# A change to a kernel

A Trainium2 kernel in Tile. Each change is traced through the code before it is run; then its result is given, and at the end why.

## The inputs

From the reference program:

~~~python
D_MODEL = 1024
BATCH = 1
SEQ = 1024
DEPTH = 1
HEAD_DIM = 64
NA_HEADS = 8
NB_HEADS = 8
NB_KV_HEADS = 2
GRID_W = 64
NA_KH_MAX = 8
NA_KW = 16
WIN = 128
BLOCK = 128
ROPE_THETA = 10000.0
D_FF = 2816
EPS = 1e-6
WIDTH_A = NA_HEADS * HEAD_DIM
WIDTH_BQ = NB_HEADS * HEAD_DIM
WIDTH_BKV = NB_KV_HEADS * HEAD_DIM
D_IN = 3 * WIDTH_A + WIDTH_BQ + 2 * WIDTH_BKV + 2 * D_MODEL
SPLITS = (WIDTH_A, 2 * WIDTH_A, 3 * WIDTH_A,
          3 * WIDTH_A + WIDTH_BQ,
          3 * WIDTH_A + WIDTH_BQ + WIDTH_BKV,
          3 * WIDTH_A + WIDTH_BQ + 2 * WIDTH_BKV,
          3 * WIDTH_A + WIDTH_BQ + 2 * WIDTH_BKV + D_MODEL)
kernel_name = "hybrid_natten_swa_gated_macaron"
_drawn_inputs = setup_inputs
def setup_inputs(seed: int = 0) -> dict:
    key = jax.random.key(seed)
    ks = jax.random.split(key, 20)
    f32 = jnp.float32
    def w(k, shape, fan_in):
        return jax.random.normal(k, shape, f32) * (fan_in ** -0.5)
    def gain(k, shape):
        return 1.0 + 0.02 * jax.random.normal(k, shape, f32)
    return {
        "x": jax.random.normal(ks[0], (BATCH, SEQ, D_MODEL), f32),
        "ffn1_norm": gain(ks[1], (DEPTH, D_MODEL)),
        "ffn1_w_gate": w(ks[2], (DEPTH, D_MODEL, D_FF), D_MODEL),
        "ffn1_w_up": w(ks[3], (DEPTH, D_MODEL, D_FF), D_MODEL),
        "ffn1_w_down": w(ks[4], (DEPTH, D_FF, D_MODEL), D_FF),
        "mix_norm": gain(ks[5], (DEPTH, D_MODEL)),
        "w_in": w(ks[6], (DEPTH, D_MODEL, D_IN), D_MODEL),
        "na_rpb": 0.1 * jax.random.normal(ks[7], (DEPTH, NA_HEADS, 2 * NA_KH_MAX - 1, 2 * NA_KW - 1), f32),
        "sink_logit": 0.5 * jax.random.normal(ks[8], (DEPTH, NB_HEADS), f32),
        "w_branch_a": w(ks[9], (DEPTH, WIDTH_A, D_MODEL), WIDTH_A),
        "w_branch_b": w(ks[10], (DEPTH, WIDTH_BQ, D_MODEL), WIDTH_BQ),
        "w_out": w(ks[11], (DEPTH, D_MODEL, D_MODEL), D_MODEL),
        "ffn2_norm": gain(ks[12], (DEPTH, D_MODEL)),
        "ffn2_w_gate": w(ks[13], (DEPTH, D_MODEL, D_FF), D_MODEL),
        "ffn2_w_up": w(ks[14], (DEPTH, D_MODEL, D_FF), D_MODEL),
        "ffn2_w_down": w(ks[15], (DEPTH, D_FF, D_MODEL), D_FF),
        "final_norm": gain(ks[16], (D_MODEL,)),
    }
def setup_inputs(seed=0):
    import zlib
    import numpy as np
    out = dict(_drawn_inputs(seed))
    spreads = {}
    factors = {'ffn1_norm': 6.131,
     'mix_norm': 8.0,
     'na_rpb': 7.705,
     'sink_logit': 8.0,
     'ffn2_norm': 7.302,
     'final_norm': 2.86}
    for name, (base, spread) in spreads.items():
        noise = np.random.default_rng([zlib.crc32(name.encode()), seed]).standard_normal(out[name].shape)
        drawn = base * np.exp(spread * noise) if base else spread * noise
        out[name] = __import__('jax').numpy.asarray(drawn.astype(out[name].dtype))
    for name, factor in factors.items():
        out[name] = (out[name] * factor).astype(out[name].dtype)
    return out
~~~

## The kernel

This version passes the check below. Parts that the changes do not touch are left out, as marked.

~~~python
from contextlib import ExitStack
import numpy as np
import concourse.bass as bass
import concourse.tile as tile
from concourse import mybir
from concourse.masks import make_identity
from concourse._compat import with_exitstack
F32 = mybir.dt.float32
F32R = mybir.dt.float32r
AF = mybir.ActivationFunctionType
ALU = mybir.AluOpType
P = 128
T = 1024
D = 1024
NC8 = D // P
NTT = T // P
FF = 2816
NF = FF // P
HD = 64
GW = 64
ROWS = T // GW
NEG = -1.0e30
BIG = 1.0e38
EPS = 1e-6
QA, KA, VA, QB, KVB, GA, GB = 0, 512, 1024, 1536, 2048, 2304, 3328
def f32v(ap):
    return ap.bitcast(F32)
@with_exitstack
def trunk_kernel(ctx, tc, x, n1, wg1, wu1, wd1, nm, win, rpb, sink, wa, wb, wo,
# ... lines 30 to 33 left out
    const = ctx.enter_context(tc.tile_pool(name="const", bufs=1))
    main = ctx.enter_context(tc.tile_pool(name="main", bufs=1))
    ps = ctx.enter_context(tc.tile_pool(name="ps", bufs=4, space=bass.MemoryType.PSUM))
    dram = ctx.enter_context(tc.tile_pool(name="dram", bufs=1, space=bass.MemoryType.DRAM))
    uid = [0]
    def nm_(s):
        uid[0] += 1
        return f"{s}_{uid[0]}"
    ident = const.tile([P, P], F32, name="ident")
    make_identity(nc, ident)
    nhalf = const.tile([P, 1], F32, name="nhalf")
    nc.gpsimd.memset(nhalf, -0.5)
    ar = {}
    fa = main.tile([P, 4096], F32, name="fa")
    fx = {}
    def new_fx(k, dt=F32):
        fx[k] = main.tile([P, 1024], dt, tag=f"fx{k}", bufs=1, name=nm_("fx"))
        return fx[k]
    def new_ar(g, dt=F32R):
        ar[g] = main.tile([P, 4, 1024], dt, tag=f"ar{g}", bufs=1, name=nm_("ar"))
        return ar[g]
    def slot(k):
        return ar[k // 4][:, k % 4, :]
    def bank(tag):
        return ps.tile([P, 512], F32, tag=tag, name=nm_(tag))
    def raw4():
        return main.tile([P, 1024], F32, tag="raw", bufs=4, name=nm_("raw"))
    def xs4():
        return main.tile([P, 1024], F32, tag="xs", bufs=2, name=nm_("xs"))
    def ws4():
        return main.tile([P, 1024], F32R, tag="ws", bufs=8, name=nm_("ws"))
    def split(dst_hi, dst_lo, src, eng=None):
        nc.scalar.copy(dst_hi, src)
        (eng or nc.vector).tensor_tensor(dst_lo, src, f32v(dst_hi), op=ALU.subtract)
    def load_split(h, l, src_ap, a, b, r=None, eng=None):
        n = a * b
        r = raw4() if r is None else r
        nc.sync.dma_start(r[:, :n].rearrange("p (a b) -> p a b", a=a), src_ap)
        split(h[:, :n], l[:, :n], r[:, :n], eng)
        return (h[:, :n].rearrange("p (a b) -> p a b", a=a), l[:, :n].rearrange("p (a b) -> p a b", a=a))
    def w_cols(w, c0, n=P):
        return w[:, c0:c0 + n].rearrange("(c p) f -> p c f", p=P)
    def load_w(w, c0, r=None, eng=None):
        return load_split(ws4(), ws4(), w_cols(w, c0), w.shape[0] // P, P, r, eng)
    def load_gain(g):
        gb = const.tile([P, 1152], F32, tag="gain", bufs=1, name=nm_("gain"))
        nc.sync.dma_start(gb[:, :D], g.partition_broadcast(P))
        return gb[:, :D]
    def normed(h, gb, xs=None, parts=1):
        xs = xs4() if xs is None else xs
        w = D // parts
        cols = [slice(i * w, (i + 1) * w) for i in range(parts)]
        st = const.tile([P, 4], F32, tag="st", bufs=4, name=nm_("st"))
# ... lines 87 to 90 left out
        nc.vector.tensor_scalar(st[:, 0:1], st[:, 0:1], 1.0 / D, EPS, op0=ALU.mult, op1=ALU.add)
        nc.gpsimd.tensor_tensor(st[:, 2:3], st[:, 0:1], nhalf, op=ALU.pow)
        for c in cols:
            nc.vector.scalar_tensor_tensor(out=xs[:, c], in0=h[:, c], scalar=st[:, 2:3], in1=gb[:, c],
                                           op0=ALU.mult, op1=ALU.mult)
        return xs
    def turned(xs):
        pts = []
        for half in range(2):
            pt = bank("d")
            for c in range(4):
                nc.tensor.transpose(pt[:, c * P:(c + 1) * P], xs[:, (half * 4 + c) * P:(half * 4 + c + 1) * P], ident)
            pts.append(pt.rearrange("p (c t) -> p c t", c=4))
        return pts
    def mm3(banks, first, last, lhs, rhs, **kw):
        for b, r in zip(banks, rhs):
            nc.tensor.matmul(b, lhs[0], r[0], start=first, stop=False, **kw)
        for b, r in zip(banks, rhs):
            nc.tensor.matmul(b, lhs[0], r[1], start=False, stop=False, **kw)
        for b, r in zip(banks, rhs):
            nc.tensor.matmul(b, lhs[1], r[0], start=False, stop=last, **kw)
    def drain(gen, n=1 << 30):
        for _ in range(n):
            if next(gen, gen) is gen:
                return
    def res(t):
        return fx[t] if t < 4 else fa[:, (t - 4) * 1024:(t - 3) * 1024]
    def transition(pre, gain, turn_tile, post, halves=1):
        h, xs = {}, {}
        n = NTT // halves
        for base in range(0, NTT, n):
            for t in (base, base + 1):
                h[t] = pre(t)
            xs[base] = normed(h.pop(base), gain)
            yield
            for t in range(base, base + n):
                if t + 2 < base + n:
                    h[t + 2] = pre(t + 2)
                if t + 1 < base + n:
                    xs[t + 1] = normed(h.pop(t + 1), gain)
                turn_tile(t, xs.pop(t))
                if t:
                    post(t - 1)
                yield
        post(NTT - 1)
    B11, B21, T2, T1, B22, T3, T4 = range(7)
    def rhs(o):
        return [ar[o][:, k:k + 2, :].rearrange("p a (b t) -> p (a b) t", b=2) for k in (0, 2)]
    kept = []
    def to_strassen(t, xs):
        pa, pb = turned(xs)
        tt = t % 4
        cols = slice(tt * P, (tt + 1) * P)
        def put(o, src, eng=None):
            h, l = rhs(o)
            split(h[:, :, cols], l[:, :, cols], src, eng)
        x11 = res(tt)[:, :512].rearrange("p (c t) -> p c t", c=4)
        x21 = res(tt)[:, 512:].rearrange("p (c t) -> p c t", c=4)
        if t < 4:
            put(B11, pa)
            put(B21, pb)
            nc.scalar.copy(x11, pa)
            nc.scalar.copy(x21, pb)
            return
        t1 = res(t)[:, :512].rearrange("p (c t) -> p c t", c=4)
        t2 = res(t)[:, 512:].rearrange("p (c t) -> p c t", c=4)
        x12_x22 = xs4()
        x12, x22 = [x12_x22[:, k:k + 512].rearrange("p (c t) -> p c t", c=4) for k in (0, 512)]
        nc.scalar.copy(x12, pa)
        nc.scalar.copy(x22, pb)
        if kept:
            nc.gpsimd.dma_start(kept[0][t - 4], x12_x22[:, :512])
        nc.vector.tensor_tensor(t1, pa, x11, op=ALU.subtract)
        nc.vector.tensor_tensor(t2, pb, t1, op=ALU.subtract)
        nc.gpsimd.tensor_tensor(x11, x22, x12, op=ALU.subtract)
        nc.gpsimd.tensor_tensor(x21, x21, t2, op=ALU.subtract)
        put(T2, t2)
        put(B22, pb)
        put(T1, t1, nc.gpsimd)
    def strassen_rest():
        for o, k in ((T3, 0), (T4, 512)):
            h, l = rhs(o)
            for tt in range(4):
                cols = slice(tt * P, (tt + 1) * P)
                split(h[:, :, cols], l[:, :, cols], res(tt)[:, k:k + 512].rearrange("p (c t) -> p c t", c=4))
    NP = NF // 2
    PRODUCTS = ("P1", "P2", "P5", "P6", "P7", "P3", "P4")
    RIGHT = dict(P1=B11, P2=B21, P6=T2, P5=T1, P7=T3, P3=B22, P4=T4)
    def products(src, n, after, at_end, extra, ring, scaled=lambda i, m, half: False):
        seq = [(i, p, m) for i in range(n) for p in PRODUCTS for m in range(2)]
        raws, lhs, snap, bks = {}, {}, {}, {}
        nraw, nsn = [0], [0]
        def raw_slot():
            r = nraw[0] % (4 + len(extra))
            nraw[0] += 1
            return res(extra[r - 4]) if r >= 4 else raw4()
        def sn():
            k = ring[nsn[0] % len(ring)]
            nsn[0] += 1
            return res(k // 2)[:, k % 2 * 512:k % 2 * 512 + 512]
        def load(i, m, half):
            r = raws[i, m, half] = raw_slot()
            nc.sync.dma_start(r.rearrange("p (c f) -> p c f", f=P), src(i, m, half))
            if scaled(i, m, half):
                nc.gpsimd.tensor_scalar_mul(r, r, 0.125)
        def prep(q):
            if q >= len(seq):
                return
            i, p, m = seq[q]
            for half in range(2):
                if (i, m, half) not in raws:
# ... lines 202 to 205 left out
            if p == "P5":
                s1 = main.tile([P, 512], F32, tag="s1", bufs=1, name=nm_("s1"))
                nc.vector.tensor_tensor(s1, a21, a22, op=ALU.add)
            elif p == "P3":
                nc.vector.tensor_tensor(a12, a12, a11, op=ALU.subtract)
            w = ws4()
            split(w[:, :512], w[:, 512:], dict(P1=a11, P2=a12, P5=s1, P6=a11, P7=a21, P3=a12, P4=a22)[p])
            if p == "P5":
                nc.vector.tensor_tensor(a21, a11, a21, op=ALU.subtract)
                nc.vector.tensor_tensor(a11, s1, a11, op=ALU.subtract)
            lhs[q] = w
        def multiply(q):
            i, p, m = seq[q]
            w = lhs.pop(q)
            h, l = rhs(RIGHT[p])
            if p in ("P1", "P6", "P7", "P4"):
                if p == "P1":
                    bks["W", m] = bank("g")
                b = bks["W", m]
            elif p == "P2":
                b = bks["X", m] = bank("g" if i == 0 else "d")
            else:
                if p == "P5":
                    bks["Y", m] = bank("d")
                b = bks["Y", m]
            for c in range(4):
                cs = slice(c * P, (c + 1) * P)
                mm3([b], c == 0 and p in ("P1", "P2", "P5"), c == 3, (w[:, cs], w[:, 512:][:, cs]),
                    [(h[:, c, :], l[:, c, :])], skip_group_check=True)
                yield
        done = [0]
        def prep_until(n):
            while done[0] < min(n, len(seq)):
                prep(done[0])
                done[0] += 1
        def run():
            for q in range(len(seq)):
                prep_until(q + 1 if q < 4 else q + 8)
                yield from multiply(q)
                after(*seq[q], bks, snap, sn)
                at_end(len(seq) - 1 - q)
        return load, prep_until, run()
    def behind(prods, first, start=-1):
        load, prep_until, run = prods
        def post(t):
            if t >= first:
                drain(run, 4)
            if t == start:
                prep_until(4)
            elif t >= 5:
                prep_until(2 * t - 4)
        return post
    def hidden(wg, wu, at_end):
        def put(i, p, src):
            nc.gpsimd.dma_start(hid[PRODUCTS.index(p), i], src)
# ... lines 261 to 299 left out
    def pair_slots(s):
        return slot(s), slot(s + 1)
    def load_pair(dst, src, eng=None):
        r = raw4()
        nc.sync.dma_start(r, src)
        split(dst[0], dst[1], r, eng)
    SOURCE = dict(P1="B11", P2="B21", P5="B11", P6="B11", P3="B22", P7="B12", P4="B21")
    class Down:
        ORDER = ("P1", "P2", "P5", "P6", "P3", "P7", "P4")
        def __init__(self, n, w, scale, place, left=None, dram=None, loads={}, ring=(22, 24, 26), shift=0):
            self.n, self.w, self.scale, self.place, self.left, self.dram, self.loads = n, w, scale, place, left, dram, loads
            self.seq = [(k, p) for k in self.ORDER for p in range(n)]
            self.dk = [k for k in self.ORDER if k in dram]
            self.nd = (n + 1) // 2
            self.raw, self.nraw, self.done, self.ent, self.tiles, self.loaded = {}, 0, 0, {}, {}, {}
            self.TAIL = min(n, 5)
            self.ring, self.shift, self.RING = ring, shift, 4 + len(ring)
            self.W = self.Y = None
        def blocks(self, name, p, n=1):
            g, k = self.place[name][p]
            while n > 1 and self.place[name][p + n - 1] != (g, k + n - 1):
                n -= 1
            if g not in self.tiles:
                t = xs4() if isinstance(g, str) else new_ar(g, F32).rearrange("p a f -> p (a f)")
                self.tiles[g] = t.rearrange("p (c f) -> p c f", f=512)
            return self.tiles[g][:, k:k + n, :]
        def load_blocks(self, name, n=None):
            p = self.loaded.get(name, 0)
            n = self.n if n is None else min(self.n, p + n)
            while p < n:
                dst = self.blocks(name, p, min(2, n - p))
                r0 = p + (self.n if name[1] == "2" else 0)
                c0 = 512 if name[2] == "2" else 0
                k = dst.shape[1]
                nc.sync.dma_start(dst, self.w[r0 * P:(r0 + k) * P, c0:c0 + 512].rearrange("(c p) f -> p c f", p=P))
                p += k
            self.loaded[name] = n
        def load_left(self, upto):
            while self.nraw <= min(upto, len(self.dk) * self.nd - 1):
                k, a = divmod(self.nraw, self.nd)
                n = min(2, self.n - 2 * a)
                r = self.raw[self.nraw] = raw4()[:, :n * 512].rearrange("p (c f) -> p c f", f=512)
                nc.sync.dma_start(r, self.dram[self.dk[k]][2 * a:2 * a + n].rearrange("c p f -> p c f"))
                self.nraw += 1
        def prep(self, e):
            k, p = self.seq[e]
            if k in self.dram:
                d = self.dk.index(k) * self.nd + p // 2
                self.load_left(d + 3)
                left = self.raw[d][:, p % 2, :]
            else:
                left = self.left(k, p)
            b11, b12, b21, b22 = [self.blocks(n, p)[:, 0, :] if n in self.loaded else None for n in ("B11", "B12", "B21", "B22")]
            if k == "P5":
                nc.vector.tensor_tensor(b11, b12, b11, op=ALU.subtract)
            elif k == "P6":
                nc.vector.tensor_tensor(b11, b22, b11, op=ALU.subtract)
                nc.gpsimd.tensor_tensor(b12, b22, b12, op=ALU.subtract)
            elif k == "P3":
                nc.gpsimd.tensor_tensor(b21, b21, b11, op=ALU.subtract)
            i = (e + self.shift) % self.RING
            s, t = (ws4(), ws4()) if i < 4 else pair_slots(self.ring[i - 4])
            split(s[:, :512], s[:, 512:], left)
            split(t[:, :512], t[:, 512:], dict(B11=b11, B12=b12, B21=b21, B22=b22)[SOURCE[k]])
            self.ent[e] = s, t
        def prep_until(self, n):
            while self.done < min(n, len(self.seq)):
                self.prep(self.done)
                self.done += 1
        def at_end(self, n):
            if n == 10:
                self.load_blocks("B11")
            elif n == 7:
                self.load_left(2)
            elif n in (6, 4, 2, 0):
                if n == 2:
                    self.load_blocks("B21")
                self.prep_until(4 - n // 2)
        def multiply(self, e, j):
            k, p = self.seq[e]
            s, t = self.ent[e]
            b = (self.W if k in ("P1", "P6", "P7", "P4") else self.Y)[j]
            js = slice(j * P, (j + 1) * P)
            mm3([b], p == 0 and k in ("P1", "P2", "P5"), p == self.n - 1, (s[:, js], s[:, 512:][:, js]),
                [(t[:, :512], t[:, 512:])], skip_group_check=True)
        def evict(self, k, j):
            w = k in ("P1", "P6", "P7", "P4")
            t = j + (4 if k in ("P5", "P7", "P4") else 0)
            n = 1 if k in ("P5", "P6", "P7", "P3") else 0
            sl = res(t)[:, n * 512:(n + 1) * 512]
            nc.vector.scalar_tensor_tensor(out=sl, in0=(self.W if w else self.Y)[j], scalar=self.scale, in1=sl,
                                           op0=ALU.mult, op1=ALU.add)
        def run(self):
            for e in range(len(self.seq) - self.TAIL):
                k, p = self.seq[e]
                if p == 0 and k == "P1":
                    self.W = [bank("g") for _ in range(4)]
                elif p == 0 and k in ("P2", "P5"):
                    self.Y = [bank("d") for _ in range(4)]
                for f in self.loads.get(e, ()):
                    f(self)
                self.prep_until(e + self.RING)
                for j in range(4):
                    self.multiply(e, j)
                if p == self.n - 1:
                    for j in range(4):
                        self.evict(k, j)
                if k in ("P7", "P4"):
                    yield e
        def tail(self, j):
            for e in range(len(self.seq) - self.TAIL, len(self.seq)):
                self.multiply(e, j)
            self.evict("P4", j)
        def into(self, tr, prods):
            first, last, done = 5 * self.n, len(self.seq) - self.RING, 0
            for e in self.run():
                for g in {first: (0, 1), last: (2, 3, 4, 6)}.get(e, ()):
                    if ar[g].dtype != F32R:
                        new_ar(g)
                if done < 5 and (self.n < 5 or (e - first) % 2 == 1):
                    next(tr)
                    done += 1
                if e >= last:
                    prods[1](min(8, 2 * (e - last + 1)))
            drain(tr)
    def down_ffn(wd, src):
        place = {n: [divmod(h0 + p, 8) for p in range(NP)] for n, h0 in (("B11", 0), ("B22", NP), ("B12", NP + 7), ("B21", 2 * NP + 7))}
        place["B22"][7:] = [(f"xs{k // 2}", k % 2) for k in range(4)]
        loads = {}
        for t in range(NTT):
            loads.setdefault(2 + t, []).append(lambda d, t=t: nc.sync.dma_start(res(t), src[t * P:(t + 1) * P, :]))
        for name, e0 in (("B12", 8), ("B22", 19)):
            for a in range((NP + 1) // 2):
                loads.setdefault(e0 + a, []).append(lambda d, name=name: d.load_blocks(name, 2))
        return Down(NP, wd, 0.5, place, dram={k: hid[i] for i, k in enumerate(PRODUCTS)}, loads=loads)
    hid = dram.tile([len(PRODUCTS), NP, P, 512], F32, name="hid")
    for t in range(4):
        new_fx(t)
    for g in range(7):
        new_ar(g)
    down = down_ffn(wd1[0], x2)
    hg = hidden(wg1[0], wu1[0], down.at_end)
    def load_x(t):
        nc.sync.dma_start(res(t), x2[t * P:(t + 1) * P, :])
    gain = load_gain(n1[0])
    load_x(0)
    for t in range(1, 4):
        load_x(t)
    for m in range(2):
        hg[0](0, m, 0)
    for t in range(4, NTT):
        load_x(t)
    for m in range(2):
        hg[0](0, m, 1)
    drain(transition(res, gain, to_strassen, behind(hg, 3, 2)))
    strassen_rest()
    drain(hg[2])
    h_d = dram.tile([T, D], F32, name="h_d")
    z_d = dram.tile([GA, T], F32, name="z_d")
    zr_d = dram.tile([5, P, T], F32, name="zr_d")
    g_d = dram.tile([2 * D, T], F32, name="g_d")
    u_d = dram.tile([4, P, 512], F32, name="u_d")
    y_d = dram.tile([D, T], F32, name="y_d")
    e_d = dram.tile([8, 8, 31, 24], F32, name="e_d")
    kept.append(u_d)
    gain = load_gain(nm[0])
    mix = {}
    groups = [[(12, 13), (14, 15)], [(16, 17), (0, 1)], [(4, 5), (8, 9)], [(2, 3), (6, 7)], [(10, 11), (18, 19)]]
    NG = len(groups)
    gates = [dc for dc in [*range(8, 16), *range(8)] if 18 + dc not in sum((p for g in groups for p in g), ())]
    def store_z(i, p, m, bks, snap, sn):
        a, b = groups[i][m]
        def view(bank, ch):
            return bank.rearrange("p (r b w) -> p b r w", r=8, w=8) if ch < 12 else bank
        def shaped(c, ch):
            return c.rearrange("p (b r w) -> p b r w", r=8, w=8) if ch < 12 else c
        def put(ch, n, c):
            if ch < 12:
                dst = z_d[ch * P:(ch + 1) * P, :].rearrange("p (b r w) -> p b r w", b=NTT, w=8)[:, :, 8 * n:8 * n + 8, :]
                nc.gpsimd.dma_start(dst.rearrange("p b r w -> p b (r w)"), c.rearrange("p (b k) -> p b k", b=NTT))
            elif ch < 18:
                nc.gpsimd.dma_start(z_d[ch * P:(ch + 1) * P, n * 512:(n + 1) * 512], c)
            else:
                nc.gpsimd.dma_start(g_d[(ch - 18) * P:(ch - 17) * P, n * 512:(n + 1) * 512], c)
        key, src, ch, n = dict(P1=("11", "W", a, 0), P2=("11", "X", a, 0), P5=("22", "Y", b, 1), P6=("21", "W", a, 1),
                               P7=("22", "W", b, 1), P3=("21", "Y", a, 1), P4=("12", "W", b, 0))[p]
        if p in ("P1", "P5", "P6", "P4"):
            c = snap[key, m] = sn()
            nc.scalar.copy(shaped(c, ch), view(bks[src, m], ch))
        else:
            c = snap[key, m]
# ... lines 491 to 493 left out
    def down1(t):
        if t >= 4:
            down.tail(t - 4)
        nc.sync.dma_start(h_d[t * P:(t + 1) * P, :], res(t))
        return res(t)
    def rope(k):
        r0 = (12 + k) * P
# ... lines 501 to 513 left out
    def v_b():
        mix["vb"] = [new_fx(k, F32R).rearrange("p (t d) -> p t d", t=NTT) for k in (0, 1)]
        r = xs4()
        nc.sync.dma_start(r, z_d[17 * P:18 * P, :])
        for n in range(2):
            pt = bank("g")
            for i in range(4):
                nc.tensor.transpose(pt[:, i * P:(i + 1) * P], r[:, (4 * n + i) * P:(4 * n + i + 1) * P], ident)
            pt = pt.rearrange("p (b s d) -> p b s d", s=2, d=HD)
            for s in range(2):
                v = mix["vb"][s][:, 4 * n:4 * n + 4, :]
                split(v[:, :, :HD], v[:, :, HD:], pt[:, :, s, :])
    def halves(a):
        return a[:HD], a[HD:]
    def hi_q(src, dst, k):
        nc.scalar.copy(halves(dst)[k], halves(src)[k])
    def lo_q(src, dst, k, eng=nc.vector):
        eng.tensor_tensor(halves(dst)[1 - k], halves(src)[k], f32v(halves(dst)[k]), op=ALU.subtract)
    def load_twice(src):
        r = raw4()
        for a in halves(r):
            nc.sync.dma_start(a, src)
        return r
    def kd_b():
        return [slot(8), slot(9)]
    def kl_b():
        return [slot(10), slot(11)]
    def qs_b(t):
        return slot((12, 13, 14, 15, 20, 21, 22, 23)[t]).rearrange("p (h k) -> p h k", h=8)
    def keep_u():
        h, l = rhs(T4)
        for i in range(2):
            r = raw4()
            nc.sync.dma_start(r.rearrange("p (t f) -> p t f", t=2), u_d[2 * i:2 * i + 2].rearrange("t p f -> p t f"))
            cols = slice(i * 256, i * 256 + 256)
            v = [a[:, :, cols].rearrange("p c (t x) -> p c t x", t=2) for a in (h, l)]
            split(v[0], v[1], r.rearrange("p (t c x) -> p c t x", t=2, c=4))
    def k_b():
        for k in range(2):
            r = load_twice(zr_d[4, k * HD:(k + 1) * HD, :])
            split(kd_b()[k], kl_b()[k], r)
    def q_b(n):
        if n == 0:
            mix["q"] = [raw4() for _ in range(4)]
            for c in range(4):
                nc.sync.dma_start(mix["q"][c], zr_d[c])
        for c in range(4):
            src = mix["q"][c][:, n * 512:(n + 1) * 512].rearrange("p (t x) -> p t x", t=4)
            for k in range(2):
                dst = ar[3 + 2 * n][:, :, (4 * k + c) * P:(4 * k + c + 1) * P]
                hi_q(src, dst, k)
                lo_q(src, dst, k)
    def gate_first():
        mix["gate"] = load_w(win[0], GA + gates[0] * P, xs4())
    hooks = {}
    def at_end(n):
        for f, *a in hooks.get(n, ()):
            f(*a)
    def hook(n, *f):
        hooks.setdefault(n, []).append(f)
# ... lines 574 to 589 left out
    e_flat = e_d.rearrange("a h r x -> (a h) r x")
    nc.gpsimd.dma_start(e_flat[:, 0:8, :], zt.rearrange("p (r x) -> p r x", r=8))
    nc.gpsimd.dma_start(e_flat[:, 23:31, :], zt.rearrange("p (r x) -> p r x", r=8))
    for a in range(8):
        nc.sync.dma_start(e_d[a, :, 8:23, :], rpb[0, :, :, 7 - a:31 - a])
    masks = const.tile([P, 1152], F32, tag="gain", bufs=1, name=nm_("masks"))
# ... lines 596 to 599 left out
    sk = main.tile([P, 8], F32, name="sk")
    nc.sync.dma_start(sk, sink[0].partition_broadcast(P))
    nsk = main.tile([P, 8], F32, name="nsk")
    nc.vector.tensor_scalar_mul(nsk, sk, -1.0)
    drain(pg[2])
    mix["lo"] = main.tile([P, 512], F32, tag="s1", bufs=1, name=nm_("s1")).rearrange("p (k s t) -> p k s t", k=2, s=2)
    heads_a = {}
    def bias_slot(s):
        return fa[:, 768 * s:768 * s + 768].rearrange("p (e k) -> p e k", e=2)
    def load_bias(s, h):
        braw = raw4()[:, :384]
        for r in range(ROWS):
            nc.sync.dma_start(braw[r * 8:(r + 1) * 8, :], e_d[:, h, 15 - r:31 - r, :].rearrange("a r x -> a (r x)"))
        for e in range(2):
            nc.vector.tensor_tensor(bias_slot(s)[:, e, :].rearrange("p (d r w) -> p d r w", d=3, r=ROWS),
                                    braw.rearrange("p (r d w) -> p d r w", d=3, w=8),
                                    mask_a[:, e, :].rearrange("p (d r w) -> p d r w", d=3, r=ROWS), op=ALU.add)
    def prep_a(hp):
        slots = [slot(k) for k in ((12, 13, 14, 15, 20) if hp % 2 == 0 else (21, 22, 23, 8, 9))]
        qs, kd, kl = slots[0:2], slots[2:4], slots[4]
        def rows(base):
            return z_d[(base + hp) * P:(base + hp + 1) * P, :]
        def load(base):
            r = raw4()
            nc.sync.dma_start(r, rows(base))
            return r
        q = load(0)
        yield
        for k in range(2):
            r = load_twice(halves(rows(4))[k])
            hi_q(q, qs[k], k)
            lo_q(q, qs[k], k, nc.gpsimd)
            yield
            nc.scalar.copy(kd[k], r)
            nc.gpsimd.tensor_tensor(halves(kl)[k], halves(r)[k], f32v(halves(kd[k])[k]), op=ALU.subtract)
            yield
        r = load(8)
        yield
        va = [new_fx(k, F32R).rearrange("p (b d) -> p b d", d=P) for k in ((2, 3) if hp % 2 == 0 else (0, 1))]
        heads_a[hp] = (qs, kd, kl, va)
        for n in range(2):
            pt = bank("d")
            for i in range(4):
                nc.tensor.transpose(pt[:, i * P:(i + 1) * P], r[:, (4 * n + i) * P:(4 * n + i + 1) * P], ident)
            bl = slice(4 * n, 4 * n + 4)
            pt = pt.rearrange("p (b s d) -> p b s d", s=2, d=HD)
            for s in range(2):
                split(va[s][:, bl, :HD], va[s][:, bl, HD:], pt[:, :, s, :])
            yield
    def u_half(c, n):
        h, l = rhs(((B11, T4), (B21, B22))[c // 4][n])
        return h[:, c % 4, :], l[:, c % 4, :]
    def gate(dc, follows):
        w = mix.pop("gate")
        bs = [bank("g"), bank("g")]
        for k, c in enumerate((4, 5, 6, 7, 0, 1, 2, 3)):
            mm3(bs, k == 0, k == NC8 - 1, (w[0][:, c, :], w[1][:, c, :]), [u_half(c, n) for n in range(2)])
            yield
            if k == 4:
                follows()
        gt = xs4()
        for n in range(2):
            nc.scalar.copy(gt[:, n * 512:(n + 1) * 512], bs[n])
        nc.gpsimd.dma_start(g_d[dc * P:(dc + 1) * P, :], gt)
    def branch_w(w, dc, eng=None):
        r, t = raw4()[:, :512], ws4()
        nc.sync.dma_start(r.rearrange("p (c f) -> p c f", f=P), w_cols(w, dc * P))
        split(t[:, :512], t[:, 512:], r, eng)
        return [t[:, k:k + 512].rearrange("p (c f) -> p c f", f=P) for k in (0, 512)]
    def branch_mm(bs, w):
        for c in range(4):
            mm3(bs, c == 0, c == 3, (w[0][:, c, :], w[1][:, c, :]),
                [(slot(c)[:, n * 512:(n + 1) * 512], slot(4 + c)[:, n * 512:(n + 1) * 512]) for n in range(2)])
            yield
    def merged(dc):
        return slot((16, 17, 18, 19, 24, 25, 26, 27)[dc])
    def branch_b():
        for c in range(4):
            load_pair((slot(c), slot(4 + c)), y_d[c * P:(c + 1) * P, :], nc.gpsimd)
        for g in (4, 6):
            new_ar(g, F32)
        nxt = branch_w(wb[0], 0, nc.gpsimd)
        for dc in range(NC8):
            w = nxt
            bs = [bank("g"), bank("g")]
            yield from branch_mm(bs, w)
            if dc + 1 < NC8:
                nxt = branch_w(wb[0], dc + 1, nc.gpsimd)
            for n in range(2):
                (nc.vector.tensor_copy if n else nc.scalar.copy)(merged(dc)[:, n * 512:(n + 1) * 512], bs[n])
    def filler():
        for dc, nxt in zip(gates, gates[1:] + [None]):
            yield from gate(dc, (lambda: None) if nxt is None else lambda: mix.update(gate=load_w(win[0], GA + nxt * P)))
        yield from branch_b()
    fill = filler()
    nfill = len(gates) * 8 + 32
    def small(name, n=2):
        return main.tile([P, 2], F32, tag=name, bufs=n, name=nm_(name))
    ybox = {}
    def units_b():
        for j in range(NTT):
            for c in range(4):
                def write(o, j=j, c=c):
                    if c == 0:
                        ybox["b"] = xs4()[:, :512].rearrange("p (c t) -> p c t", c=4)
                    lo = mix["lo"][:HD, c % 2]
                    nc.scalar.copy(lo, o[HD:])
                    for s in range(2):
                        nc.vector.tensor_tensor(ybox["b"][s * HD:s * HD + HD, c, :], o[:HD, s, :], lo[:, s, :], op=ALU.add)
                    if c == 3:
                        nc.gpsimd.dma_start(y_d[:512, j * P:(j + 1) * P].rearrange("(c p) t -> p c t", p=P), ybox["b"])
                g = c // 2
                yield dict(j=j, q=[(qs_b(j)[:, 4 * s + c, :], qs_b(j)[s * HD:s * HD + HD, 4 * s + c, :]) for s in range(2)],
                           kd=[kd_b()[g]] * 2, kl=kl_b()[g], v=[mix["vb"][g]], bias=[mask_b] * 2,
                           sink=[nsk[:, 2 * c + s:2 * c + s + 1] for s in range(2)], write=write)
    def units_a():
        for hp in range(4):
            qs, kd, kl, va = heads_a[hp]
            for s in range(2):
                load_bias(s, 2 * hp + s)
            for j in range(NTT):
                def write(o, j=j, hp=hp):
                    y = fa[:, 3072:4096]
                    lo = mix["lo"][:HD, j % 2]
                    nc.scalar.copy(lo, o[HD:, :, 0, :])
                    nc.vector.tensor_tensor(lo, o[:HD, :, 1, :], lo, op=ALU.add)
                    for s in range(2):
                        rows = slice(s * HD, s * HD + HD)
                        nc.vector.tensor_tensor(y[rows].rearrange("p (r b w) -> p r b w", r=ROWS, w=8)[:, :, j, :],
                                                o[:HD, s, 0, :].rearrange("p (r w) -> p r w", w=8),
                                                lo[:, s, :].rearrange("p (r w) -> p r w", w=8), op=ALU.add)
                    if j == NTT - 1 and hp < 3:
                        nc.gpsimd.dma_start(y_d[512 + hp * P:512 + (hp + 1) * P, :], y)
                edge = 1 if j in (0, NTT - 1) else 0
                tj = slice(j * P, (j + 1) * P)
                yield dict(j=j, q=[(qs[s][:, tj], qs[s][s * HD:s * HD + HD, tj]) for s in range(2)], kd=kd, kl=kl, v=va,
                           bias=[bias_slot(s)[:, edge, :] for s in range(2)], sink=None, write=write)
    npair = [0]
    def scores(un):
        j = un["j"]
        k0, k1 = max(j - 1, 0), min(j + 2, NTT)
        nw = (k1 - k0) * P
        moff = (k0 - j + 1) * P
# ... lines 743 to 745 left out
        for s in range(2):
            b = bank("d")
            nc.tensor.matmul(b[:, :nw], un["q"][s][0], un["kd"][s][:, k0 * P:k1 * P], start=True, stop=False)
            nc.tensor.matmul(b[:, :nw], un["q"][s][1], un["kl"][s * HD:s * HD + HD, k0 * P:k1 * P], start=False, stop=True)
            pr = fa[:, 1536 + (2 * (npair[0] % 2) + s) * (384 + ext):][:, :ext + nw]
            if ext:
                nc.vector.tensor_copy(pr[:, 0:1], un["sink"][s])
            nc.vector.tensor_tensor_reduce(out=pr[:, ext:], in0=b[:, :nw], in1=un["bias"][s][:, moff:moff + nw], scale=-1.0,
                                           scalar=un["sink"][s] if ext else BIG, op0=ALU.add, op1=ALU.min,
                                           accum_out=nmx[:, s:s + 1])
            nc.scalar.activation(pr, pr, AF.Exp, scale=-1.0, bias=nmx[:, s:s + 1], accum_out=ssum[:, s:s + 1])
            un["pr"].append(pr[:, ext:])
        npair[0] += 1
        nc.vector.reciprocal(rc, ssum)
        nc.vector.tensor_scalar_mul(un["pr"][0], un["pr"][0], rc[:, 0:1])
        nc.scalar.activation(un["pr"][1], un["pr"][1], AF.Copy, scale=rc[:, 1:2])
    def turn(un):
        nk = un["nk"]
        un["p"] = [ws4()[:, :768].rearrange("p (k s t) -> p k s t", k=3, s=2) for _ in range(2)]
        for s in range(2):
            pt = bank("d")
            for i in range(nk):
                nc.tensor.transpose(pt[:, i * P:(i + 1) * P], un["pr"][s][:, i * P:(i + 1) * P], ident)
            if len(un["v"]) == 2:
                dst = [un["p"][s][:, :nk, k, :] for k in range(2)]
            else:
                dst = [un["p"][k][:, :nk, s, :] for k in range(2)]
            split(dst[0], dst[1], pt[:, :nk * P].rearrange("p (k t) -> p k t", k=nk))
    def values(un):
        b = bank("g")
        last = un["nk"] - 1
        if len(un["v"]) == 2:
            o = b.rearrange("p (s k t) -> p s k t", s=2, k=2)
            for s in range(2):
                for i in range(last + 1):
                    nc.tensor.matmul(o[:, s], un["v"][s][:, un["k0"] + i, :], un["p"][s][:, i], start=i == 0, stop=i == last)
        else:
            o = b[:, :256].rearrange("p (s t) -> p s t", s=2)
            for i in range(last + 1):
                for k in range(2):
                    nc.tensor.matmul(o, un["v"][0][:, un["k0"] + i, :], un["p"][k][:, i], start=i + k == 0, stop=i + k == last + 1)
        un["write"](o)
    pipe = []
    rate = (nfill - 8) / 64.0
    spent = 0.0
    def filling(share):
        nonlocal spent
        spent += rate * share
        drain(fill, int(spent))
        spent -= int(spent)
    def all_units():
        yield from units_b()
        yield from units_a()
    source = all_units()
    preps = {0: 22, 1: 35, 2: 43, 3: 51}
    prep = None
    for n in range(1 << 30):
        got = next(source, None)
        if got is not None:
            scores(got)
        pipe.insert(0, got)
        for hp, n0 in preps.items():
            if n == n0:
                prep = prep_a(hp)
        if prep:
            drain(prep, 1)
        filling(0.5)
        if len(pipe) > 1 and pipe[1] is not None:
            turn(pipe[1])
        if prep:
            drain(prep, 1)
        filling(0.5)
        if len(pipe) > 2 and pipe[2] is not None:
            values(pipe[2])
        pipe = pipe[:3]
        if not any(pipe):
            break
    drain(fill)
    for c in range(3):
        load_pair((slot(c), slot(4 + c)), y_d[512 + c * P:512 + (c + 1) * P, :])
    split(slot(3), slot(7), fa[:, 3072:4096])
    for t in range(NTT):
        if t < 4:
            new_fx(t)
        nc.sync.dma_start(res(t), h_d[t * P:(t + 1) * P, :])
    left_d = dram.tile([4, 4, P, 512], F32, name="left_d")
    def quarter(k, p):
        m = merged(p + (4 if k in ("P2", "P4") else 0))
        return m[:, :512] if k in ("P1", "P2") else m[:, 512:]
    place = dict(B11=[(2, p) for p in range(4)], B21=[(2, 4 + p) for p in range(4)],
                 B12=[(0, p) for p in range(4)], B22=[(0, 4 + p) for p in range(4)])
    down = Down(4, wo[0], 1.0, place, quarter, {k: left_d[i] for i, k in enumerate(("P5", "P6", "P3", "P7"))},
                {0: [lambda d: d.load_blocks("B12"), lambda d: d.load_blocks("B22"), lambda d: d.load_left(2)]}, (20, 22), 2)
    for name in ("B11", "B21"):
        down.load_blocks(name)
    def a_prep(dc):
        r, rb = raw4(), xs4()
        nc.sync.dma_start(r, g_d[dc * P:(dc + 1) * P, :])
        nc.sync.dma_start(rb, g_d[D + dc * P:D + (dc + 1) * P, :])
        w = branch_w(wa[0], dc, nc.gpsimd)
        nc.scalar.activation(r, r, AF.Sigmoid)
        nc.scalar.activation(rb, rb, AF.Sigmoid)
        nc.vector.tensor_tensor(merged(dc), merged(dc), rb, op=ALU.mult)
        return r, w
    def combine(p):
        a11, a12, a22 = [quarter(k, p) for k in ("P1", "P2", "P4")]
        a21 = merged(p)[:, 512:]
        s = [x[:, k:k + 512] for x in (xs4(), xs4()) for k in (0, 512)]
        for i, (a, b, op) in enumerate(((a21, a22, ALU.add), (s[0], a11, ALU.subtract), (a12, s[1], ALU.subtract),
                                        (a11, a21, ALU.subtract))):
            nc.gpsimd.tensor_tensor(s[i], a, b, op=op)
            nc.sync.dma_start(left_d[i, p], s[i])
    order = [dc for p in range(4) for dc in (p, p + 4)]
    nxt = a_prep(order[0])
    for i, dc in enumerate(order):
        r, w = nxt
        if i + 1 < NC8:
            nxt = a_prep(order[i + 1])
        else:
            down.prep_until(2)
        bs = [bank("g"), bank("g")]
        drain(branch_mm(bs, w))
        for n in range(2):
            sl = slice(n * 512, (n + 1) * 512)
            nc.vector.tensor_tensor(r[:, sl], bs[n], r[:, sl], op=ALU.mult)
        nc.vector.tensor_tensor(merged(dc), merged(dc), r, op=ALU.add)
        if i % 2:
            combine(i // 2)
    gain = load_gain(n2[0])
    merge = down
    down = down_ffn(wd2[0], h_d)
    hg = hidden(wg2[0], wu2[0], down.at_end)
    def down2(t):
        if t >= 4:
            merge.tail(t - 4)
        nc.sync.dma_start(h_d[t * P:(t + 1) * P, :], res(t))
        return res(t)
    merge.into(transition(down2, gain, to_strassen, behind(hg, 4), 2), hg)
    strassen_rest()
    drain(hg[2])
    gain = load_gain(nf)
    def finish(t):
        y = normed(res(t), gain, raw4() if t in (5, 7) else None, 2)
        for n in range(2):
            sl = slice(n * 512, (n + 1) * 512)
            nc.sync.dma_start(out2[t * P:(t + 1) * P, sl], y[:, sl])
    for n, _ in enumerate(down.run()):
        if n in (2, 5, 8, 11):
            finish(n // 3)
    for t in range(4, NTT):
        down.tail(t - 4)
        finish(t)
def _consts():
# ... lines 899 to 903 left out
    rope = np.stack([np.tile(cos.T, (4, 1)), np.tile(np.concatenate([-sin.T, sin.T]), (2, 1))]).astype(np.float32)
# ... lines 905 to 912 left out
    for cols in ((left, full, right), (full, full, full)):
        m = np.stack([rok[:, None, :, None] & c[None, :, None, :] for c in cols], axis=2)
        sets.append(np.where(m, 0.0, NEG).reshape(P, 384))
    mask_a = np.stack(sets).astype(np.float32)
    q = np.arange(P)
# ... lines 918 to 921 left out
_INS = ['x', 'ffn1_norm', 'ffn1_w_gate', 'ffn1_w_up', 'ffn1_w_down', 'mix_norm', 'w_in', 'na_rpb', 'sink_logit',
        'w_branch_a', 'w_branch_b', 'w_out', 'ffn2_norm', 'ffn2_w_gate', 'ffn2_w_up', 'ffn2_w_down', 'final_norm']
_OUTS = [((1, 1024, 1024), 'float32')]
def kernel(**inputs):
    import concourse.bacc as _bacc
    from concourse.bass_utils import run_bass_kernel_spmd as _run
    nc = _bacc.Bacc("TRN2", target_bir_lowering=False, num_devices=1)
    arrays, args = {}, []
    data = {name: inputs[name] for name in _INS}
    data.update(_consts())
    for name, v in data.items():
        a = np.ascontiguousarray(v)
        arrays[f"in_{name}_dram"] = a
        args.append(nc.dram_tensor(f"in_{name}_dram", a.shape, mybir.dt.from_np(a.dtype), kind="ExternalInput").ap())
    for i, (shape, dtype) in enumerate(_OUTS):
        dt = mybir.dt.from_np(np.dtype(dtype))
        args.append(nc.dram_tensor(f"out_{i}_dram", shape, dt, kind="ExternalOutput").ap())
# ... lines 939 to 943 left out
~~~

## The check

Each version is built for the chip and then run in the instruction-level simulator with its race detector on. The run must end, and the outputs must be finite and agree with the reference within bounds. A version can fail by a data race, a semaphore race, a deadlock, NaN or inf, wrong values, a read of memory that it has not written, or a refusal by the build. The simulator fills memory that was never written with NaN and refuses most reads of bytes that still belong to an earlier tile. Tile gives a tile its slot at its first write; tiles of one tag take their slots in the order in which the code first writes them, while other ready work may be reordered; a deadlock over slots is found when the kernel is built.

## Change 1, to the kernel above

~~~diff
--- before.py
+++ after.py
@@ -154,19 +154,17 @@
             return
         t1 = res(t)[:, :512].rearrange("p (c t) -> p c t", c=4)
         t2 = res(t)[:, 512:].rearrange("p (c t) -> p c t", c=4)
-        x12_x22 = xs4()
-        x12, x22 = [x12_x22[:, k:k + 512].rearrange("p (c t) -> p c t", c=4) for k in (0, 512)]
-        nc.scalar.copy(x12, pa)
-        nc.scalar.copy(x22, pb)
-        if kept:
-            nc.gpsimd.dma_start(kept[0][t - 4], x12_x22[:, :512])
         nc.vector.tensor_tensor(t1, pa, x11, op=ALU.subtract)
         nc.vector.tensor_tensor(t2, pb, t1, op=ALU.subtract)
-        nc.gpsimd.tensor_tensor(x11, x22, x12, op=ALU.subtract)
+        nc.gpsimd.tensor_tensor(x11, t2, x11, op=ALU.subtract)
         nc.gpsimd.tensor_tensor(x21, x21, t2, op=ALU.subtract)
         put(T2, t2)
         put(B22, pb)
         put(T1, t1, nc.gpsimd)
+        if kept:
+            x12 = xs4()[:, :512]
+            nc.scalar.copy(x12.rearrange("p (c t) -> p c t", c=4), pa)
+            nc.gpsimd.dma_start(kept[0][t - 4], x12)
     def strassen_rest():
         for o, k in ((T3, 0), (T4, 512)):
             h, l = rhs(o)
@@ -666,23 +664,26 @@
         nc.sync.dma_start(r.rearrange("p (c f) -> p c f", f=P), w_cols(w, dc * P))
         split(t[:, :512], t[:, 512:], r, eng)
         return [t[:, k:k + 512].rearrange("p (c f) -> p c f", f=P) for k in (0, 512)]
-    def branch_mm(bs, w):
+    Y_A, Y_B = ((12, 15), (13, 10), (14, 11), (20, 21)), ((0, 4), (1, 5), (2, 6), (3, 7))
+    def branch_mm(bs, w, y):
         for c in range(4):
             mm3(bs, c == 0, c == 3, (w[0][:, c, :], w[1][:, c, :]),
-                [(slot(c)[:, n * 512:(n + 1) * 512], slot(4 + c)[:, n * 512:(n + 1) * 512]) for n in range(2)])
+                [[slot(k)[:, n * 512:(n + 1) * 512] for k in y[c]] for n in range(2)])
             yield
+    def load_y(slots, r0, eng):
+        load_pair([slot(k) for k in slots], y_d[r0:r0 + P, :], eng)
     def merged(dc):
         return slot((16, 17, 18, 19, 24, 25, 26, 27)[dc])
     def branch_b():
         for c in range(4):
-            load_pair((slot(c), slot(4 + c)), y_d[c * P:(c + 1) * P, :], nc.gpsimd)
+            load_y(Y_B[c], c * P, nc.gpsimd)
         for g in (4, 6):
             new_ar(g, F32)
         nxt = branch_w(wb[0], 0, nc.gpsimd)
         for dc in range(NC8):
             w = nxt
             bs = [bank("g"), bank("g")]
-            yield from branch_mm(bs, w)
+            yield from branch_mm(bs, w, Y_B)
             if dc + 1 < NC8:
                 nxt = branch_w(wb[0], dc + 1, nc.gpsimd)
             for n in range(2):
@@ -814,6 +815,9 @@
             turn(pipe[1])
         if prep:
             drain(prep, 1)
+        if n in (59, 60, 61):
+            c = (59, 60, 61).index(n)
+            load_y(Y_A[c], 512 + c * P, nc.gpsimd)
         filling(0.5)
         if len(pipe) > 2 and pipe[2] is not None:
             values(pipe[2])
@@ -821,9 +825,7 @@
         if not any(pipe):
             break
     drain(fill)
-    for c in range(3):
-        load_pair((slot(c), slot(4 + c)), y_d[512 + c * P:512 + (c + 1) * P, :])
-    split(slot(3), slot(7), fa[:, 3072:4096])
+    split(slot(20), slot(21), fa[:, 3072:4096])
     for t in range(NTT):
         if t < 4:
             new_fx(t)
@@ -838,6 +840,7 @@
                 {0: [lambda d: d.load_blocks("B12"), lambda d: d.load_blocks("B22"), lambda d: d.load_left(2)]}, (20, 22), 2)
     for name in ("B11", "B21"):
         down.load_blocks(name)
+    new_ar(1, F32)
     def a_prep(dc):
         r, rb = raw4(), xs4()
         nc.sync.dma_start(r, g_d[dc * P:(dc + 1) * P, :])
@@ -850,7 +853,7 @@
     def combine(p):
         a11, a12, a22 = [quarter(k, p) for k in ("P1", "P2", "P4")]
         a21 = merged(p)[:, 512:]
-        s = [x[:, k:k + 512] for x in (xs4(), xs4()) for k in (0, 512)]
+        s = [slot(4 + 2 * (p % 2) + k // 2)[:, k % 2 * 512:k % 2 * 512 + 512] for k in range(4)]
         for i, (a, b, op) in enumerate(((a21, a22, ALU.add), (s[0], a11, ALU.subtract), (a12, s[1], ALU.subtract),
                                         (a11, a21, ALU.subtract))):
             nc.gpsimd.tensor_tensor(s[i], a, b, op=op)
@@ -864,7 +867,7 @@
         else:
             down.prep_until(2)
         bs = [bank("g"), bank("g")]
-        drain(branch_mm(bs, w))
+        drain(branch_mm(bs, w, Y_A))
         for n in range(2):
             sl = slice(n * 512, (n + 1) * 512)
             nc.vector.tensor_tensor(r[:, sl], bs[n], r[:, sl], op=ALU.mult)
~~~

### Trace

1. Hunks in order.
- `to_strassen`: the `x12_x22` staging tile (tag `xs`) and its two ScalarE copies go. `x11` becomes `t2 - x11` on GpSimd. When `kept` is set, a 512-column `xs4()` tile now copies `pa` late and is stored to `kept[0][t - 4]`.
- `branch_mm(bs, w, y)`: takes a slot table. `Y_A` is (12,15),(13,10),(14,11),(20,21) and `Y_B` is (0,4),(1,5),(2,6),(3,7). `load_y` wraps `load_pair`.
- `branch_b`: passes `Y_B`, the same slots as before.
- Main loop: at n = 59, 60, 61 it loads three of branch A's y rows into slot pairs.
- After `drain(fill)`: only the split of `fa[:, 3072:4096]` remains, into slots 20 and 21.
- After `down.load_blocks` of B11 and B21: `new_ar(1, F32)`.
- `combine`: staging moves from two `xs` tiles to slots 4 to 7.
- Final branch loop: `branch_mm(bs, w, Y_A)`.

2. Is `t2 - x11` the old value? `t1 = pa - x11`, so t1 = x12 - x11. `t2 = pb - t1` = x22 - x12 + x11. Subtracting x11 leaves x22 - x12, the old T3 apart from fp32 rounding. `t2` lies in `res(t)` in `fa` and `x11` in `fx`, so GpSimd sees SBUF only. Output and in1 are the same view, element for element. `x21` still subtracts `t2`, and T4 is unchanged.

3. What went with the removed copies? ScalarE reads of `pa` and `pb` went, but `put(B22, pb)` still reads `pb`, and `pa` is read by `t1` and, in the second pass, by the late copy. Bank tag `d` has 4 buffers and a tile uses two, so holding `pa` longer blocks nothing for ever.

4. Can the late `xs4()` deadlock over 2 slots? In `transition`, `xs[t + 1]` is written before `turn_tile(t, ...)`, so xs[t] and xs[t+1] hold both slots. The staging tile needs xs[t] released, which follows its eight transposes, already ahead of the `pa` read. The next normed tile, t+2, is first written after it and takes whichever slot frees: the staging after its DMA, or xs[t+1] after its turn. At t = 7 no later normed tile remains in this pass. The wait has a way out.

5. `kept[0][t - 4]` is [P, 512], and the staging slice is [P, 512]. The permuted view and the plain slice name the same contiguous 512 columns. `keep_u` reads it with (t c x), as before.

6. Loads at n = 59 to 61: are the destinations idle? Units 0 to 31 are branch B; hp 0 to 3 take 32-39, 40-47, 48-55, 56-63. Slots 12 to 15 hold hp 2's `qs` and `kd`, last read by `scores` at n = 55. Slots 10 and 11 are `kl_b`, last read at n = 31. hp 3 uses 21, 22, 23, 8, 9, none of which is loaded here. The slots are idle.

7. Is `y_d` written first? hp 2's last `write` is unit 55, run by `values` at n = 57, and it stores rows 768 to 895. The load of c = 2 comes at n = 61, rows 768 to 895. hp 0 and hp 1 stored at n = 41 and 49. Tracing order is write before read, and Tile orders the DRAM tile.

8. `split(slot(20), slot(21), ...)` comes after the loop: hp 3's slot 21 is last read by `scores` at n = 63, and hp 2's slot 20 at n = 55. `fa[:, 3072:4096]` holds hp 3's y, written through n = 65, and `res(t)` reloads of `fa` are traced later. The order is right.

9. Do slots 10 and 11 survive until `branch_mm` reads them? Between load and read stands `for name in ("B11", "B21"): down.load_blocks(name)`. The `place` table, not altered, gives `B11=[(2, p) ...]` and `B21=[(2, 4 + p) ...]`. `blocks` finds `g = 2` absent from `tiles` and runs `new_ar(g, F32)`, which executes `ar[2] = main.tile(...)` under tag `ar2` with `bufs=1`. This replaces the whole of slots 8 to 11.

10. Which tile does the read name? `slot(k)` is `ar[k // 4][:, k % 4, :]`, and `branch_mm` evaluates `slot(k)` inside its generator, in the last loop, after `load_blocks`. For c = 0, (12,15) both lie in `ar[3]`: correct. For c = 1, slot 13 is correct, but slot 10 is row 2 of the new `ar[2]`. That row is 512-blocks 4 and 5, which are B21 p = 0 and 1, rows of `wo`. For c = 2, slot 11 is blocks 6 and 7, B21 p = 2 and 3. The old tile with the low parts is released with no reader. The previous layout kept y in groups 0 and 1, which `place` touches only when `run()` starts.

11. Consequence in `mm3`: `nc.tensor.matmul(b, lhs[0], r[1], ...)`. `lhs[0]` is a view of `ws4()`, F32R. `r[1]` is a view of the new tile, F32. So a matmul gets one F32R and one F32 operand. Every other matmul printed pairs F32R with F32R, and every transpose F32 with F32; `into` likewise re-tiles groups whose dtype is not F32R. The Trainium skill does not say that this mix is refused, but fp32 and fp32r are distinct matmul formats, and an operand check at build would meet it at `order[0]`, c = 1, n = 0.

12. If it were built, are the bytes read written? B21 is fully loaded by DMA, four blocks, so there is no NaN. The product would add w_hi times unrelated `wo` rows in place of a residue about 2^-12 the size of y, in two of four chunks. That would be far outside any bound for a split-precision result.

13. Remaining places. `new_ar(1, F32)`: old slots 4 to 7 were Y_B's low parts, last read in `branch_b`, finished by `drain(fill)`. `combine` at p uses slots 4,5 or 6,7 alternately; p = 0 writes 4,5, p = 1 writes 6,7, p = 2 returns to 4,5 after its DMAs. All four s[k] are 512 wide and distinct. In `into`, group 1 is now F32, so `new_ar(1)` runs at e = 20 and restores F32R before `put`.

14. `prep_until(2)` with shift 2 takes i = 2 and 3, both `ws4` pairs; slots 20,21 are first taken at e = 2, inside `run`, after the last branch matmul. That check clears.

15. Weighing: the certain fault is step 10, independent of schedule, because the name `slot(10)` resolves at trace time to the `wo` tile. Its first face is the mixed F32R/F32 matmul while the kernel is being built; its second, if accepted, is wrong values. The forecast is a refusal by the build, with wrong values as the alternative.

Verdict before the run: the build refuses it (chance of passing: 4 in 100).

### Result

The version was refused by the build.

~~~text
AssertionError: matmul: lhsT has dtype dt.float32r and rhs dt.float32; when either input is float32 or float32r both must have the same dtype (the compiler back end fails NEFF generation with NCC_IBIR034 "Mixing of 32-bit and non-32-bit Matmult inputs not supported"); tensor_copy one operand into a tile of the other's dtype
  line 870, in trunk_kernel: drain(branch_mm(bs, w, Y_A))
  line 114, in drain: if next(gen, gen) is gen:
  line 670, in branch_mm: mm3(bs, c == 0, c == 3, (w[0][:, c, :], w[1][:, c, :]),
  line 109, in mm3: nc.tensor.matmul(b, lhs[0], r[1], start=False, stop=False, **kw)
~~~

## Trying a fix

Steps 10 and 11 found it: `rhs dt.float32` is `r[1]`, a view of `slot(10)` in the F32 group 2 made by `load_blocks`; `lhsT` is the F32R `ws4()` half. Slot 11 is the same slip. `Y_A` needs eight slots in groups 3 and 5.

~~~diff
--- before.py
+++ after.py
@@ -665,5 +665,5 @@
         split(t[:, :512], t[:, 512:], r, eng)
         return [t[:, k:k + 512].rearrange("p (c f) -> p c f", f=P) for k in (0, 512)]
-    Y_A, Y_B = ((12, 15), (13, 10), (14, 11), (20, 21)), ((0, 4), (1, 5), (2, 6), (3, 7))
+    Y_A, Y_B = ((12, 15), (13, 14), (20, 22), (21, 23)), ((0, 4), (1, 5), (2, 6), (3, 7))
     def branch_mm(bs, w, y):
         for c in range(4):
@@ -816,6 +816,6 @@
         if prep:
             drain(prep, 1)
-        if n in (59, 60, 61):
-            c = (59, 60, 61).index(n)
+        if n in (59, 60, 64):
+            c = (59, 60, 64).index(n)
             load_y(Y_A[c], 512 + c * P, nc.gpsimd)
         filling(0.5)
@@ -826,5 +826,5 @@
             break
     drain(fill)
-    split(slot(20), slot(21), fa[:, 3072:4096])
+    split(slot(21), slot(23), fa[:, 3072:4096])
     for t in range(NTT):
         if t < 4:
~~~

Slots 12 to 15 and 20 to 23 stay F32R and keep their tiles until the last `branch_mm`. Slot 22 is read by `scores` through n = 63, so its load moves to n = 64, which the loop reaches before it breaks at 66. The `Down` ring takes 20 to 23 only inside `run`. The main remaining risk is a fault behind the refusal, such as slot waits among `xs` or `raw` tiles, but their release order looks sound. Chance of passing: 86 in 100.

The patched version passed the check.

The pass confirms that the patch cures the fault: both halves of y stay in F32R tiles with their bytes. It was not run on a chip. It gives up only the third load's lead, from n = 61 to n = 64. "`Y_A` needs eight slots in groups 3 and 5" is too strong: the reads need F32R tiles whose groups are not re-tiled before the last branch loop has been traced, and the kernel before the change met that with groups 0 and 1. No hunk was tested alone.

## Why change 1 failed

The rule comes from the message: if either matmul input is float32 or float32r, both must have the same dtype.

In the kernel before the change, the same `place` and loads were harmless: branch A's y stood in slots 0 to 7, and the old contents of slots 8 to 11 had no later reader. Its groups 0 and 1 were not re-tiled before the last branch loop had been traced.

On a chip. The build refuses this version, so no program exists and nothing reaches a chip.

The trace in hindsight. The forecast was right. Steps 9 to 11 decided it.

Step 10 errs in "groups 0 and 1, which `place` touches only when `run()` starts": `place` there names only groups 2 and 0, and group 1 appears nowhere in it.

Step 12's "about 2^-12 the size of y" has no printed support.

Step 11's open doubt, whether the mix is refused, is settled by the message. Step 12's wrong values were never run; the patched version avoids them, since its `Y_A` names no slot of group 2.

To carry over. When a change moves data into slots addressed by a name looked up at use, list every call that re-tiles that group between the write and the read, including ones driven by unaltered tables such as `place`, and check both the bytes and the dtype that the read then gets.
